# A change to a kernel

A Trainium2 kernel in Tile. Each change is traced through the code before it is run; then its result is given, and at the end why.

## The inputs

From the reference program:

~~~python
D_MODEL = 2048
BATCH = 1
SEQ = 1024
DEPTH = 1
D_MIX = D_MODEL
RET_HEAD_DIM = 128
RET_HEADS = (D_MIX // 2) // RET_HEAD_DIM
RET_WIDTH = RET_HEADS * RET_HEAD_DIM
RET_CHUNK = 128
RET_THETA = 10000.0
RET_DECAY_BASE = 5
GN_EPS = 1e-5
ATT_HEAD_DIM = 128
ATT_HEADS = (D_MIX - RET_WIDTH) // ATT_HEAD_DIM
ATT_KV_HEADS = 2
ATT_WIDTH = ATT_HEADS * ATT_HEAD_DIM
ATT_KV_WIDTH = ATT_KV_HEADS * ATT_HEAD_DIM
WINDOW = 128
ATT_BLOCK = 128
ROPE_THETA = 500000.0
ROPE_DIMS = ATT_HEAD_DIM // 4
NORM_EPS = 1e-6
MASK_VALUE = -1e30
D_IN_PROJ = 4 * RET_WIDTH + 2 * ATT_WIDTH + 2 * ATT_KV_WIDTH
kernel_name = "hybrid_retention_window_gqa_block"
_drawn_inputs = setup_inputs
def setup_inputs(seed: int = 0) -> dict:
    key = jax.random.key(seed)
    ks = jax.random.split(key, 10)
    x = jax.random.normal(ks[0], (BATCH, SEQ, D_MODEL), jnp.float32)
    w_in = jax.random.normal(ks[1], (DEPTH, D_MODEL, D_IN_PROJ), jnp.float32) * (D_MODEL ** -0.5)
    w_out = jax.random.normal(ks[2], (DEPTH, D_MIX, D_MODEL), jnp.float32) * (D_MIX ** -0.5)
    norm_w = 1.0 + 0.01 * jax.random.normal(ks[3], (DEPTH, D_MODEL), jnp.float32)
    exps = RET_DECAY_BASE + jnp.arange(RET_HEADS, dtype=jnp.float32)
    base_logit = jnp.log(2.0 ** exps - 1.0)
    decay_fwd = base_logit[None] + 0.01 * jax.random.normal(ks[4], (DEPTH, RET_HEADS), jnp.float32)
    decay_bwd = base_logit[None] + 0.01 * jax.random.normal(ks[5], (DEPTH, RET_HEADS), jnp.float32)
    gn_w = 1.0 + 0.01 * jax.random.normal(ks[6], (DEPTH, RET_WIDTH), jnp.float32)
    gn_b = 0.01 * jax.random.normal(ks[7], (DEPTH, RET_WIDTH), jnp.float32)
    sink = jax.random.normal(ks[8], (DEPTH, ATT_HEADS), jnp.float32)
    final_norm_w = 1.0 + 0.01 * jax.random.normal(ks[9], (D_MODEL,), jnp.float32)
    return {"x": x, "w_in": w_in, "w_out": w_out, "norm_w": norm_w,
            "decay_fwd": decay_fwd, "decay_bwd": decay_bwd, "gn_w": gn_w, "gn_b": gn_b,
            "sink": sink, "final_norm_w": final_norm_w}
def setup_inputs(seed=0):
    import zlib
    import numpy as np
    out = dict(_drawn_inputs(seed))
    spreads = {}
    factors = {'norm_w': 7.269, 'gn_w': 8.0, 'gn_b': 8.0, 'sink': 8.0, 'final_norm_w': 5.569}
    for name, (base, spread) in spreads.items():
        noise = np.random.default_rng([zlib.crc32(name.encode()), seed]).standard_normal(out[name].shape)
        drawn = base * np.exp(spread * noise) if base else spread * noise
        out[name] = __import__('jax').numpy.asarray(drawn.astype(out[name].dtype))
    for name, factor in factors.items():
        out[name] = (out[name] * factor).astype(out[name].dtype)
    return out
~~~

## The kernel

This version passes the check below. Parts that the changes do not touch are left out, as marked.

~~~python
from collections import deque
from contextlib import ExitStack
import concourse.bass as bass
import concourse.tile as tile
from concourse import mybir
from concourse.masks import make_identity
from concourse._compat import with_exitstack
F32 = mybir.dt.float32
F32R = mybir.dt.float32r
BF16 = mybir.dt.bfloat16
AF = mybir.ActivationFunctionType
ALU = mybir.AluOpType
AX = mybir.AxisListType
PSUM = bass.MemoryType.PSUM
DRAM = bass.MemoryType.DRAM
P = 128
S = 1024
D = 2048
KT = D // P
NT = S // P
HALF = 512
RH = 8
AH = 8
KVH = 2
GN_EPS = 1e-5
NORM_EPS = 1e-6
SCALE = float(P) ** -0.5
M = 4
PRODUCTS = (1, 2, 6, 5, 7, 3, 4)
ON_X = (1, 6, 7, 4)
BLOCKS = {
# ... lines 32 to 34 left out
T_RQ, T_RK, T_RV, T_RG, T_AQ, T_AK, T_AV, T_AG = 0, 8, 16, 24, 32, 40, 42, 44
EARLY = ("akv", "aq0", "aq1", "rk0", "rq0")
LATE = ("rv0", "rk1", "rq1", "rv1")
GATES = ("ag0", "ag1", "rg0", "rg1")
PHASES = ((0, EARLY), (1, EARLY + LATE), (0, LATE + GATES), (1, GATES))
AHEAD = 2
ORDERED = {getattr(mybir.EngineType, n) for n in ("PE", "SP", "Pool", "Activation", "DVE")}
# ... lines 42 to 48 left out
):
    nc = tc.nc
    x, w_in, w_out, out = x[0], w_in[0], w_out[0], out[0]
    const = ctx.enter_context(tc.tile_pool(name="const", bufs=1))
    dram = ctx.enter_context(tc.tile_pool(name="dram", bufs=1, space=DRAM))
    psp = ctx.enter_context(tc.tile_pool(name="psp", bufs=4, space=PSUM))
    def right(name):
        return tc.tile_pool(name=name, bufs=1, reuse_waits="tile", side="right")
    def pj():
        return psp.tile([P, HALF], F32, name="pj", tag="pj", bufs=4)
    def ax():
        return psp.tile([P, HALF], F32, name="ax", tag="ax", bufs=4)
    def low(dst, src, high):
        nc.vector.tensor_tensor(out=dst, in0=src, in1=high.bitcast(F32), op=ALU.subtract)
    def split(dst_h, dst_l, src):
        nc.scalar.copy(out=dst_h, in_=src)
        low(dst_l, src, dst_h)
    def add(dst, a, b):
        nc.vector.tensor_tensor(out=dst, in0=a, in1=b, op=ALU.add)
    def sub(dst, a, b):
        return nc.vector.tensor_tensor(out=dst, in0=a, in1=b, op=ALU.subtract)
    def mm3(po, aH, aL, bH, bL, first=True, last=True, **kw):
        nc.tensor.matmul(po, aH, bH, start=first, stop=False, **kw)
        nc.tensor.matmul(po, aH, bL, start=False, stop=False, **kw)
        nc.tensor.matmul(po, aL, bH, start=False, stop=last, **kw)
    def behind(it, ins):
        if it:
            tc.keep_in_program_order(ins)
    def blk(i, n=1):
        return slice(i * P, (i + n) * P)
    def half(i):
        return slice(i * HALF, (i + 1) * HALF)
    def chunks(t):
        return t.rearrange("p (c e) -> p c e", e=P)
    ctx.enter_context(tc.manual_schedule(engines={mybir.EngineType.PE, mybir.EngineType.SP, mybir.EngineType.Pool}))
    jobs = []
    def start(job):
        if next(job, True) is None:
            jobs.append(job)
    def tick():
        jobs[:] = [j for j in jobs if next(j, True) is None]
    def idle(n):
        for _ in range(n):
            yield
    def together(*parts):
        parts = list(parts)
        while parts:
            parts = [p for p in parts if next(p, True) is None]
            yield
    pr = [dram.tile([P, S], F32, name=f"pr{i}") for i in range(52)]
    mix = [dram.tile([P, S], F32, name=f"mix{i}") for i in range(KT)]
    kept = [{i: dram.tile([P, 2, M, HALF], F32R, name=f"kept{k}_{i}") for i in PRODUCTS} for k in range(2)]
    ident = const.tile([P, P], F32, name="ident")
    make_identity(nc, ident)
    vec_t = const.tile([P, KT + 2 * RH], F32, name="vec_t")
    nw, gw, gb = vec_t[:, 0:KT], vec_t[:, KT:KT + RH], vec_t[:, KT + RH:]
    rms = const.tile([P, NT], F32, name="rms")
    neg_half = const.tile([P, NT], F32, name="neg_half")
    nc.vector.memset(neg_half, -0.5)
    combp = ctx.enter_context(tc.tile_pool(name="comb", bufs=1))
    wp = ctx.enter_context(tc.tile_pool(name="wp", bufs=1))
    w_v = w_in.rearrange("(k p) c -> p k c", p=P)
    def comb_tile(i):
        return combp.tile([P, 2, M, HALF], F32R, name=f"c{i}", tag=f"c{i}")
    def ct():
        return wp.tile([P, HALF], F32, name="ct", tag="ct", bufs=8)
    def operand(src, k0=0, k1=M):
        wH, wL = (wp.tile([P, M, 2 * P], F32R, name=n, tag=n, bufs=AHEAD) for n in ("wH", "wL"))
        split(wH[:, k0:k1], wL[:, k0:k1], src[:, k0:k1])
        return wH, wL
    def quarter(part, b, n, k):
        t = wp.tile([P, M, 2 * P], F32, name=f"a{n}{k}", tag=f"a{n}{k}")
        k0, c0 = (2 * part + k - 1) * M, BLOCKS[b] + 2 * P * (n - 1)
        nc.sync.dma_start(out=t, in_=w_v[:, k0:k0 + M, c0:c0 + 2 * P])
        return t
    QUARTERS = ((1, 1), (1, 2), (2, 1), (2, 2))
    units = [(part, b) for part, blocks in PHASES for b in blocks]
    w_next = {}
    def operands():
        for u in range(len(units)):
            a = dict(w_next)
            if u == 0:
                for (n, k), last in zip(QUARTERS + QUARTERS[:2], (False, False, True, True, True, True)):
                    if (n, k, last) == (1, 1, False):
                        op = operand(a[n, k], 0, 2)
                        yield
                        split(*(t[:, 2:4] for t in op), a[n, k][:, 2:4])
                        yield op
                        continue
                    op = operand(a[n, k])
                    if last:
                        w_next[n, k] = quarter(*units[1], n, k)
                    yield op
                continue
            def then(n, k):
                if u + 1 < len(units):
                    w_next[n, k] = quarter(*units[u + 1], n, k)
                else:
                    place_free(n, k)
            a11, a12, a21, a22 = (a[q] for q in QUARTERS)
            yield operand(a11)
            op = operand(a12)
            s2 = wp.tile([P, M, 2 * P], F32, name="s2", tag="s2")
            behind(clock[0] >= 33, sub(a11, a11, a21))
            sub(s2, a22, a11)
            yield op
            yield operand(s2)
            add(a21, a21, a22)
            op = operand(a21)
            then(2, 1)
            yield op
            op = operand(a11)
            sub(s2, a12, s2)
            then(1, 1)
            if u + 1 < len(units):
                then(1, 2)
            yield op
            op = operand(s2)
            if u + 1 == len(units):
                then(1, 2)
            yield op
            op = operand(a22)
            then(2, 2)
            yield op
    def combine(b11, b12, b21, b22, tmp, sink):
        t = {1: b11, 2: b21, 7: b12, 3: b22}
        def sums():
            t1, t2 = tmp(), tmp()
            sub(t1, b12, b11)
            sub(t2, b22, t1)
            t.update({5: t1, 6: t2, 4: t2})
        def put(i):
            if i == 7:
                sub(b12, b22, b12)
            if i == 4:
                sub(t[4], b21, t[4])
            split(*sink(i), t[i])
        return sums, put
    done, seen = set(), set()
    comb = {}
    stores = []
    def flush():
        for first, dst, t in stores:
            if first:
                nc.sync.dma_start(out=dst, in_=t)
            else:
                nc.gpsimd.dma_start(out=dst, in_=t, accum_op=ALU.add)
        stores.clear()
    def evict(b, i, a, bank, held):
        def store(n, m, t):
            stores.append((b not in seen, pr[BLOCKS[b] // P + 2 * n + a][:, half(m)], t))
        if i in (1, 6, 5, 4):
            t = ct()
            nc.scalar.copy(out=t, in_=bank)
            if i == 4:
                store(1, 0, t)
            else:
                held[i, a] = t
        else:
            t = held.pop(({2: 1, 7: 5, 3: 6}[i], a))
            add(t, bank, t)
            store(*{2: (0, 0), 7: (1, 1), 3: (0, 1)}[i], t)
    ops, ready = operands(), deque()
    unscaled = []
    def prepare():
        if (op := next(ops, None)) is not None:
            ready.append(op)
    def first_block(b, of):
        ops_, t = {}, 0
        for m, order in ((0, QUARTERS), (1, QUARTERS[2:] + QUARTERS[:2])):
            for n, k in order:
                if k == 1:
                    banks = [pj(), pj()]
                if t not in (3, 4):
                    prepare()
                if t not in (4, 5):
                    ops_[n, k] = ready.popleft()
                wH, wL = ops_[n, k]
                for q in range(M):
                    if q == M - 1:
                        flush()
                    for a in range(2):
                        cH, cL = of[k, m]
                        mm3(banks[a], wH[:, q, blk(a)], wL[:, q, blk(a)], cH[:, q], cL[:, q], k == 1 and q == 0, k == 2 and q == M - 1)
                        if k == 2 and q == M - 1:
                            e = ct()
                            nc.scalar.copy(out=e, in_=banks[a])
                            (unscaled if m == 0 else stores).append((True, pr[BLOCKS[b] // P + 2 * (n - 1) + a][:, half(m)], e))
                    advance()
                t += 1
        seen.add(b)
        on_done(0, b)
    def project(on_done, on_free):
        for p, (part, blocks) in enumerate(PHASES):
            for b in blocks:
                if b == blocks[0] and p == 0:
                    first_block(b, quarters)
                    continue
                X, Y = [pj(), pj()], [pj(), pj()]
                held = {}
                for i in PRODUCTS:
                    prepare()
                    wH, wL = ready.popleft()
                    bank, c = (X if i in ON_X else Y), comb[i]
                    for k in range(M):
                        if k == M - 1:
                            flush()
                        for a in range(2):
                            w = blk(a)
                            mm3(bank[a], wH[:, k, w], wL[:, k, w], c[:, 0, k], c[:, 1, k],
                                k == 0 and i in (1, 2, 5), k == M - 1, skip_group_check=True)
                            if k == M - 1:
                                evict(b, i, a, bank[a], held)
# ... lines 262 to 269 left out
    PART = D // 2
    stp_ = ExitStack()
    st = stp_.enter_context(right("st"))
    src0 = st.tile([P, 2, M, S], F32, name="src", tag="src")
    xh = {}
    xs = {}
    for i, of in ((7, [(t, 0) for t in range(4)]), (5, [(t, 1) for t in range(4)]), (6, [(4, 0), (4, 1), (5, 0), (5, 1)]),
                  (4, [(6, 0), (6, 1), (7, 0), (7, 1)])):
        xs[i] = combp.tile([P, 4, PART], F32, name="xt", tag=f"c{i}")
        xh.update({of[j]: xs[i][:, j] for j in range(4)})
    junk = combp.tile([P, 2, PART], BF16, name="junk", tag="c3")
    def load_x(q, t):
        q.dma_start(out=xh[t, 0][:, half(0)], in_=x[blk(t), half(0)])
    def load_xs(dst, t, n, c):
        nc.sync.dma_start(out=dst, in_=x[blk(t, n), c].rearrange("(t p) c -> p t c", p=P))
    ssx = st.tile([P, 3, NT], F32, name="ssx")
    def squares(t, i, act, q=None):
        c, to = slice(0, PART) if q is None else half(q), 2 if i == 1 else q or 0
        if act:
            nc.scalar.activation(out=junk[:, 0, c], in_=xh[t, i][:, c], func=AF.Square, accum_out=ssx[:, to, t:t + 1])
        else:
            nc.vector.tensor_tensor_reduce(out=junk[:, 1, c], in0=xh[t, i][:, c], in1=xh[t, i][:, c], scale=1.0, scalar=0.0,
                                           op0=ALU.mult, op1=ALU.add, accum_out=ssx[:, to, t:t + 1])
    def factors_of(a, b):
        rs, ss = rms[:, a:b], ssx[:, :, a:b]
        if a < 4:
            add(ss[:, 0], ss[:, 0], ss[:, 1])
        nc.vector.scalar_tensor_tensor(out=rs, in0=ss[:, 0], scalar=D * NORM_EPS, in1=ss[:, 2], op0=ALU.add, op1=ALU.add)
        nc.gpsimd.tensor_tensor(out=rs, in0=rs, in1=neg_half[:, a:b], op=ALU.pow)
    def scale_x(t):
        if t == NT - 1:
            nc.scalar.activation(out=xh[t, 0], in_=xh[t, 0], func=AF.Copy, scale=rms[:, t:t + 1])
        else:
            nc.vector.tensor_scalar(out=xh[t, 0], in0=xh[t, 0], scalar1=rms[:, t:t + 1], scalar2=None, op0=ALU.mult)
    def turn(dst, parts, k):
        pt = ax()
        for i, part in enumerate(parts):
            nc.tensor.transpose(pt[:, blk(i)], part, ident)
        nc.scalar.activation(out=dst, in_=pt, func=AF.Copy, scale=nw[:, k:k + 1])
    def turn_x(m, k):
        turn(src0[:, k // M, k % M, half(m)], [xh[4 * m + i, 0][:, blk(k)] for i in range(4)], k)
    def keep(part):
        for i in PRODUCTS:
            for hl in range(2):
                assert held_part[i] == part
                nc.sync.dma_start(out=kept[part][i][:, hl].bitcast(F32), in_=comb[i][:, hl].bitcast(F32))
                yield from idle(6 if part == 0 else 12)
        kept_parts.add(part)
    held_part, kept_parts = {}, set()
    parts = [[], []]
    def parts_of(part, src):
        parts[part] += [combine(*(src[:, s, 2 * j:2 * j + 2, half(m)] for s in range(2) for m in range(2)),
                                lambda: st.tile([P, 2, HALF], F32, name="tt", bufs=4),
                                lambda i, j=j: tuple(comb[i][:, hl, 2 * j:2 * j + 2] for hl in range(2))) for j in range(2)]
    def hold(i, part):
        comb[i] = comb_tile(i)
        held_part[i] = part
    def second_part():
        x2 = x[:, PART:].rearrange("s (h c) -> s h c", h=2)
        src = None
        for j in range(2):
            for m in range(2):
                xp = []
                for t in range(4 * m, 4 * m + 4):
                    xp.append(st.tile([P, 2, 2 * P], F32, name="xp", bufs=4))
                    nc.sync.dma_start(out=xp[-1], in_=x2[blk(t), :, 2 * P * j:2 * P * (j + 1)])
                yield from idle(10)
                for i in range(4):
                    nc.vector.tensor_scalar(out=xp[i], in0=xp[i], scalar1=rms[:, 4 * m + i:4 * m + i + 1], scalar2=None, op0=ALU.mult)
                yield from idle(3)
                if src is None:
                    src = st.tile([P, 2, M, S], F32, name="src", tag="src")
                for s in range(2):
                    for i in range(2):
                        turn(src[:, s, 2 * j + i, half(m)], [xp[t][:, s, blk(i)] for t in range(4)], (2 + s) * M + 2 * j + i)
                        yield
        parts_of(1, src)
        for sums, _ in parts[1]:
            yield from idle(4)
            sums()
    vec = st.tile([KT, P], F32, name="vec")
    all_manual = ExitStack()
    all_manual.enter_context(tc.manual_schedule(engines=ORDERED))
    a11 = w_next[1, 1] = wp.tile([P, M, 2 * P], F32, name="a11", tag="a11")
    def half_of_a11(k0):
        c0 = BLOCKS[units[0][1]]
        nc.sync.dma_start(out=a11[:, k0:k0 + 2], in_=w_v[:, k0:k0 + 2, c0:c0 + 2 * P])
    load_x(nc.sync, 0)
    nc.scalar.dma_start(out=vec, in_=norm_w[0].rearrange("(k p) -> k p", p=P))
    half_of_a11(0)
    load_x(nc.scalar, 1)
    load_x(nc.sync, 2)
    load_x(nc.scalar, 3)
    half_of_a11(2)
    load_xs(xs[7][:, :, half(1)], 0, 4, half(1))
    w_next[1, 2] = quarter(*units[0], 1, 2)
    def load_row(t):
        nc.sync.dma_start(out=xs[6 if t < 6 else 4][:, t % 2 * 2:t % 2 * 2 + 2].rearrange("p a b -> p (a b)"), in_=x[blk(t)])
    load_row(4)
    w_next[2, 1] = quarter(*units[0], 2, 1)
    load_row(5)
    w_next[2, 2] = quarter(*units[0], 2, 2)
    load_row(6)
    load_row(7)
    for t in (0, 2):
        load_xs(xs[5][:, t:t + 2], t, 2, slice(PART, D))
    def rotate(pool, table, sets):
        for m in range(2):
            cs = [pool.tile([P, HALF], F32, name=f"rt{k}") for k in range(2)]
            for k in range(2):
                nc.sync.dma_start(out=cs[k], in_=table[:, k, half(m)])
            for of in sets:
                ts = [pool.tile([P, HALF], F32, name=f"rx{k}") for k in range(2)]
                for t, runs in zip(ts, of):
                    n = runs[0][2]
                    for i, (c, r, _) in enumerate(runs):
                        nc.sync.dma_start(out=t[i * n:(i + 1) * n], in_=pr[c][r:r + n, half(m)])
                yield from idle(5)
                n = of[0][0][2]
                u = slice(0, n * len(of[0]))
                for t, f in zip(ts, cs):
                    behind(True, nc.vector.tensor_tensor(out=t[u], in0=t[u], in1=f[u], op=ALU.mult))
                yield
                add(ts[0][u], ts[0][u], ts[1][u])
                yield from idle(2)
                for i, (c, r, _) in enumerate(of[0]):
                    nc.sync.dma_start(out=pr[c][r:r + n, half(m)], in_=ts[0][i * n:(i + 1) * n])
                yield
    def rotate_att(pool, *sets):
        return rotate(pool, rot_a, [([(c, 0, 32) for c in tiles], [(c, r, 16) for c in tiles for r in (16, 0)]) for tiles in sets])
    def transposed(src):
        for b in range(2):
            pt = ax()
            for t in range(4):
                nc.tensor.transpose(pt[:, blk(t)], src[:, blk(b * 4 + t)], ident)
            yield b, pt
    clock = [0]
    since = {}
    finished = set()
    def needs(*blocks):
        while not all(b in done for b in blocks):
            yield
        while clock[0] < max(since[b] for b in blocks) + 8:
            yield
    def attention():
        with right("att") as att:
            bnd = att.tile([P, 3 * P], F32, name="bnd")
            nc.sync.dma_start(out=bnd, in_=band)
            snk = att.tile([P, AH], F32, name="snk")
            nc.sync.dma_start(out=snk, in_=sink.to_broadcast([P, AH]))
            kv = {}
            def fetch(n, c):
                kv[n] = att.tile([P, S], F32, name="ld", bufs=2)
                nc.sync.dma_start(out=kv[n], in_=pr[c])
            def take_k():
                kv["k"] = kH, kL = [att.tile([P, S], F32R, name="k" + c) for c in "HL"]
                split(kH, kL, kv["ldk"])
            def take_v():
                kv["v"] = vH, vL = [att.tile([P, NT, P], F32R, name="v" + c) for c in "HL"]
                for b, pt in transposed(kv["ldv"]):
                    split(vH[:, 4 * b:4 * b + 4], vL[:, 4 * b:4 * b + 4], chunks(pt))
                    yield
            def heads(i):
                q = att.tile([P, 2, S], F32, name="q")
                for h in range(2):
                    nc.sync.dma_start(out=q[:, h], in_=pr[T_AQ + i + h])
                (kH, kL), (vH, vL) = kv["k"], kv["v"]
                st = {}
                def window(n):
                    return max(n - 1, 0), min(n + 2, NT)
                def queries(n):
                    st["q", n] = qH, qL = [att.tile([P, 2, P], F32R, name="qb" + c, bufs=2) for c in "HL"]
                    split(qH, qL, q[:, :, blk(n)])
                def scores(n):
                    lo, hi = window(n)
                    w = (hi - lo) * P
                    moff = (lo - n + 1) * P
                    qH, qL = st.pop(("q", n))
                    for h in range(2):
                        sp = ax()
                        mm3(sp[:, 0:w], qH[:, h], qL[:, h], kH[:, lo * P:hi * P], kL[:, lo * P:hi * P])
                        st["s", n, h] = s = att.tile([P, 3 * P + 1], F32, name="s", bufs=4)
                        sink_h = snk[:, i + h:i + h + 1]
                        nm = att.tile([P, 1], F32, name="nm", bufs=4)
# ... lines 454 to 457 left out
                        den = att.tile([P, 1], F32, name="den", bufs=4)
                        nc.scalar.activation(out=s[:, 0:w + 1], in_=s[:, 0:w + 1], func=AF.Exp, scale=-1.0, bias=nm, accum_out=den)
                        nc.vector.reciprocal(out=den, in_=den)
                        nc.vector.tensor_scalar(out=s[:, 0:w], in0=s[:, 0:w], scalar1=den, scalar2=None, op0=ALU.mult)
                def turn(n):
                    lo, hi = window(n)
                    st["p", n] = pH, pL = [att.tile([P, 3, 2, P], F32R, name="p" + c) for c in "HL"]
                    for h in range(2):
                        s, pt = st.pop(("s", n, h)), ax()
                        for j in range(hi - lo):
                            nc.tensor.transpose(pt[:, blk(j)], s[:, blk(j)], ident)
                        split(pH[:, 0:hi - lo, h], pL[:, 0:hi - lo, h], chunks(pt[:, 0:(hi - lo) * P]))
                def values(n):
                    lo, hi = window(n)
                    pH, pL = st.pop(("p", n))
                    if n % 2 == 0:
                        st["po"] = ax()
                    po = st["po"].rearrange("p (n h e) -> p n h e", n=2, h=2)
                    for j in range(hi - lo):
                        mm3(po[:, n % 2], vH[:, lo + j], vL[:, lo + j], pH[:, j], pL[:, j], j == 0, j == hi - lo - 1)
                    if n % 2 == 1:
                        nc.scalar.copy(out=q[:, :, blk(n - 1, 2)].rearrange("p h (n e) -> p n h e", n=2), in_=po)
                    if n % 4 == 3:
                        for h in range(2):
# ... lines 482 to 506 left out
            def later():
                yield from needs("aq1")
                yield from rotate_att(att, range(T_AQ + 4, T_AQ + 8))
# ... lines 510 to 522 left out
    lg, qd, kd, cd = (const.tile([P, H2], F32, name=n) for n in ("lg", "qd", "kd", "cd"))
    def decays():
        passing = wp.tile([P, 4 * H2 + 5 + P], F32, name="passing", tag="ct", bufs=8)
        dec, au, az, aq = (passing[:, i * H2:(i + 1) * H2] for i in range(4))
        stp, gn = passing[:, 4 * H2:4 * H2 + 5], passing[0:H2, 4 * H2 + 5:]
        for r0, of in ((0, gn_w), (RH, gn_b)):
# ... lines 529 to 535 left out
        nc.scalar.copy(out=vec_t[:, KT:], in_=pt[:, 0:H2])
# ... lines 537 to 559 left out
    def retention():
        with right("ret") as ret:
            df = ret.tile([P, P], F32, name="df")
            db = ret.tile([P, P], F32, name="db")
# ... lines 564 to 567 left out
            rot = ret.tile([P, 2, S], F32, name="rot")
            HP = P // 2
            def fetch(name, c, h):
                t = ret.tile([P, S], F32, name=name, tag=name)
                nc.sync.dma_start(out=t, in_=pr[c + h])
                beside = []
                def pair(i):
                    beside.append(ret.tile([P, HALF], F32, name="rx", tag="sd" if h == 0 and c == T_RQ else "rx", bufs=2))
                    for r in (0, HP):
                        nc.sync.dma_start(out=beside[i][r:r + HP], in_=pr[c + h][HP - r:P - r, half(i)])
# ... lines 578 to 588 left out
            def fetch_v(h):
                yield from needs("rv" + str(h // 4))
                t = ret.tile([P, S], F32, name="vT", tag="vdq")
                nc.sync.dma_start(out=t, in_=pr[T_RV + h])
                yield from idle(5)
                vs[h] = t
            def next_of(name, c, h):
                if h < RH:
                    yield from idle(2)
                    yield from needs(("rk" if c == T_RK else "rq") + str(h // 4))
                    yield from fetch(name, c, h)
            def head(h):
                dT = ret.tile([P, P], F32, name="dT", tag="dT")
# ... lines 602 to 610 left out
                for b in range(2):
# ... lines 612 to 616 left out
                    sd = ret.tile([P, 4, P], F32, name="sd", tag="sd", bufs=2)
# ... lines 618 to 622 left out
                v = ret.tile([P, NT, P], F32, name="v_tok")
# ... lines 624 to 628 left out
                k_tok = ret.tile([P, NT, P], F32, name="k_tok", tag="y")
# ... lines 630 to 633 left out
                vd = ret.tile([P, NT, 2, P], F32, name="vd", tag="vdq")
# ... lines 635 to 637 left out
                sH, sL = (ret.tile([P, 2 * NT - 2, P], F32R, name="s" + c) for c in "HL")
                prev = None
                def outer(i0):
                    kvp = ax()
                    todo = []
                    for i in range(i0, min(i0 + 2, NT - 1)):
                        for d in range(2):
                            c, to = (NT - 1 - i, NT - 2 - i) if d else (i, i + 1)
                            p = kvp[:, blk(len(todo))]
                            nc.tensor.matmul(p, k_tok[:, c], vd[:, c, d], start=True, stop=True)
                            todo.append((i, d, to, p))
                    return todo
                ahead = outer(0)
                yield
                for i0 in range(2, NT + 2, 2):
                    todo, ahead = ahead, (outer(i0) if i0 < NT else None)
                    for i, d, to, p in todo:
                        if d == 0:
                            cur = ret.tile([P, 2, P], F32, name="st", bufs=2)
                        if i == 0:
                            nc.vector.tensor_copy(out=cur[:, d], in_=p)
                        else:
                            nc.vector.scalar_tensor_tensor(out=cur[:, d], in0=prev[:, d], scalar=cd[:, d * RH + h:d * RH + h + 1],
                                                           in1=p, op0=ALU.mult, op1=ALU.add)
                        split(sH[:, 2 * to + d - 1], sL[:, 2 * to + d - 1], cur[:, d])
                        if d == 1:
                            prev = cur
                    yield
                qhl = ret.tile([P, 2, S], F32R, name="qhl", tag="vdq")
                qH, qL = qhl[:, 0], qhl[:, 1]
                split(qH, qL, qT)
                start(next_of("qT", T_RQ, h + 1))
                y = ret.tile([P, NT, P], F32, name="y", tag="y")
                bn = ret.tile([P, NT, 6], F32, name="bn")
                mv = ret.tile([P, NT, 2], F32, name="mv")
                yield from idle(2)
                def cross(c0):
                    cr = ax().rearrange("p (c d e) -> p c d e", d=2, e=P)
                    for t in range(2):
                        c = c0 + t
                        lo, hi = (1 if c == 0 else 0), (1 if c == NT - 1 else 2)
                        mm3(cr[:, t, lo:hi], qH[:, blk(c)], qL[:, blk(c)], *(s[:, 2 * c + lo - 1:2 * c + hi - 1] for s in (sH, sL)))
                    yield
                    for d in range(2):
# ... lines 682 to 687 left out
                def inner(b):
                    yi = ax()
                    for t in range(4):
                        nc.tensor.matmul(yi[:, blk(t)], sds[b][:, t], v[:, 4 * b + t], start=True, stop=True)
                    nc.scalar.copy(out=y[:, 4 * b:4 * b + 4], in_=chunks(yi))
                    yield
                yield from inner(0)
# ... lines 695 to 701 left out
            def normed(h, y, bn, mv):
# ... lines 703 to 707 left out
                rs = ret.tile([P, NT], F32, name="rstd")
                nc.vector.tensor_scalar(out=rs, in0=mv[:, :, 1], scalar1=GN_EPS, scalar2=None, op0=ALU.add)
                nc.gpsimd.tensor_tensor(out=rs, in0=rs, in1=neg_half, op=ALU.pow)
                yield from idle(2)
# ... lines 712 to 724 left out
                yield
                for dst, yo in outs:
                    nc.sync.dma_start(out=dst, in_=yo)
                finished.add(h)
            def heads():
# ... lines 730 to 744 left out
    def advance():
        clock[0] += 1
        if clock[0] == 33:
            all_manual.close()
        tick()
    parts_of(0, src0)
    quarters = {}
    def turn_and_split(s, k, t):
        turn_x(1, s * M + k)
        split(t[:, 0, k], t[:, 1, k], src0[:, s, k, half(1)])
    def rounded(s, k, pt):
        nc.scalar.activation(out=comb[s + 1][:, 0, k], in_=pt, func=AF.Copy, scale=nw[:, s * M + k:s * M + k + 1])
    def left_over(s, k, pt):
        t = comb[s + 1]
        nc.vector.scalar_tensor_tensor(out=t[:, 1, k], in0=pt, scalar=nw[:, s * M + k:s * M + k + 1], in1=t[:, 0, k].bitcast(F32),
                                       op0=ALU.mult, op1=ALU.subtract)
    def keep_bank(s, k, pt):
        to, w = src0[:, s, k, half(0)], nw[:, s * M + k:s * M + k + 1]
        if k % 2:
            nc.scalar.activation(out=to, in_=pt, func=AF.Copy, scale=w)
        else:
            nc.vector.tensor_scalar(out=to, in0=pt, scalar1=w, scalar2=None, op0=ALU.mult)
    def rest_of_first():
        yield
        for k in range(M):
            yield
            pt = ax()
            for t in range(4):
                nc.tensor.transpose(pt[:, blk(t)], xh[t, 0][:, blk(M + k)], ident)
            for read in (rounded, keep_bank, left_over) if k % 2 else (rounded, left_over, keep_bank):
                read(1, k, pt)
            squares(k, 0, k % 2 == 0, 1)
    def sums_of_x():
        ready = {8: (4, 6), 11: (6, 8), 17: (0, 4)}
        both = {5: 4, 7: 5, 8: 6, 10: 7}
        second = {13: 0, 14: 1, 15: 2, 16: 3}
        scaled = {9: (4,), 11: (5,), 12: (6, 7)}
        for n in range(1, 18):
            yield
            if n in ready:
                factors_of(*ready[n])
            if n in both:
                squares(both[n], 0, True)
                squares(both[n], 1, False)
            for t in scaled.get(n, ()):
                scale_x(t)
            if n in second:
                squares(second[n], 1, n < 15)
    def scale_first():
        factors, rows = ct(), ct()
        nc.vector.tensor_copy(out=chunks(factors), in_=rms[:, 0:4].rearrange("p (t o) -> p t o", o=1).broadcast_to([P, 4, P]))
        yield from idle(2)
        pt = ax()
        for t in range(4):
            nc.tensor.transpose(pt[:, blk(t)], factors[:, blk(t)], ident)
        nc.scalar.copy(out=rows, in_=pt)
        yield
        def scale(t):
            nc.vector.tensor_tensor(out=t, in0=t, in1=rows, op=ALU.mult)
        for s in range(2):
            for k in range(M):
                scale(src0[:, s, k, half(0)])
                if k % 2:
                    yield
        yield from idle(31 - clock[0])
        for first, dst, e in unscaled:
            scale(e)
            stores.append((first, dst, e))
            yield
    def rest_of_x():
        yield from idle(15)
        b12 = combp.tile([P, 2, M, HALF], F32R, name="b12", tag="c7")
        for s in range(2):
            if s == 1:
                hold(3, 0)
            t = comb[3] if s else b12
            quarters[s + 1, 1] = t[:, 0], t[:, 1]
            for k in range(M):
                turn_and_split(s, k, t)
                if (s, k) == (0, 3):
                    start(scale_first())
                yield
        yield from idle(23 - clock[0])
        for i in (1, 2):
            for _, put in parts[0]:
                put(i)
                yield
        yield from idle(31 - clock[0])
        for sums, _ in parts[0]:
            sums()
            yield
        for i in (6, 5, 7, 4):
            hold(i, 0)
            yield from idle({6: 31, 5: 37, 7: 42, 4: 48}[i] - clock[0])
            for _, put in parts[0]:
                put(i)
                yield
        start(keep(0))
        start(second_part())
        yield from idle(60)
        start(decays())
    pts = [ax() for k in range(M)]
    idling = pj()
    def turn_ident(n):
        for _ in range(n):
            nc.tensor.matmul(idling[:, 0:P], ident, ident, start=True, stop=True)
    for i in (1, 2):
        hold(i, 0)
        quarters[i, 0] = comb[i][:, 0], comb[i][:, 1]
    turn_ident(8)
    for t in range(4):
        for k in range(M):
            nc.tensor.transpose(pts[k][:, blk(t)], xh[t, 0][:, blk(k)], ident)
        if t == 0:
            squares(t, 0, True, 0)
            pv = pj()
            nc.tensor.transpose(pv[:, 0:KT], vec, ident[0:KT, 0:KT])
            nc.scalar.copy(out=vec_t[:, 0:KT], in_=pv[:, 0:KT])
            nc.vector.tensor_scalar(out=nw, in0=nw, scalar1=D ** 0.5, scalar2=None, op0=ALU.mult)
        if t == 1:
            squares(t, 0, False, 0)
            prepare()
        turn_ident(2)
    for k in range(M):
        rounded(0, k, pts[k])
        left_over(0, k, pts[k])
        if k == 1:
            prepare()
    for k in range(M):
        keep_bank(0, k, pts[k])
    for t in (2, 3):
        squares(t, 0, t == 2, 0)
    for job in (rest_of_first(), rest_of_x(), sums_of_x()):
        start(job)
    to_load = deque()
    def reload(part):
        yield
        while to_load:
            i = to_load.popleft()
            for hl in range(2):
                nc.sync.dma_start(out=comb[i][:, hl].bitcast(F32), in_=kept[part][i][:, hl].bitcast(F32))
                yield from idle(3)
# ... lines 887 to 904 left out
    def on_done(p, b):
        if b in done:
            since.setdefault(b, clock[0])
        if p == 1 and b == "akv":
            start(attention())
        if p == 2 and b == "rq1":
            start(residual())
    GROUPS = D // HALF
    OUT = ((0, 0), (0, 1), (1, 0), (1, 1))
    res = [dram.tile([P, D], F32, name=f"res{t}") for t in range(NT)]
# ... lines 915 to 919 left out
    def residual():
        for t in range(NT):
            nc.sync.dma_start(out=res[t], in_=x[blk(t)])
            yield from idle(12)
    PLACES = {(1, 1): (("wp", "a21"), ("wp", "a11")), (1, 2): (("wo", "r0"), ("wo", "r1")),
              (2, 1): (("wp", "a12"), ("wp", "s2")), (2, 2): (("wp", "a22"), ("wo", "r2"))}
    wo_next = {q: [None, None] for q in QUARTERS}
    def half_quarter(u, n, k, j, place):
        part, pair = OUT[u]
        pool, tag = place[j]
        t = pools[pool].tile([P, 2, HALF], F32, name=tag, tag=tag)
        k0 = (RH if part == 0 else 0) + (k - 1) * M + 2 * j
        nc.sync.dma_start(out=t, in_=wo_v[:, k0:k0 + 2, half(2 * pair + n - 1)])
        return t
    def place_free(n, k):
        for q, j in {(2, 1): (((1, 1), 0),), (1, 1): (((1, 1), 1),), (1, 2): (((2, 1), 0), ((2, 1), 1)), (2, 2): (((2, 2), 0),)}[n, k]:
            wo_next[q][j] = half_quarter(0, *q, j, PLACES[q])
    def wide(src):
        wH, wL = (wp.tile([P, 2, HALF], F32R, name=n, tag=n, bufs=AHEAD) for n in ("wH", "wL"))
        split(wH, wL, src)
        return wH, wL
    def out_operands():
        at = dict(PLACES)
        for u in range(len(OUT)):
            a11, a12, a21, a22 = (list(wo_next[q]) for q in QUARTERS)
            def then(n, k, j, place):
                if u + 1 < len(OUT):
                    wo_next[n, k][j] = half_quarter(u + 1, n, k, j, place)
            for j in range(2):
                yield wide(a11[j])
            for j in range(2):
                op = wide(a12[j])
                sub(a11[j], a11[j], a21[j])
                add(a21[j], a21[j], a22[j])
                sub(a22[j], a22[j], a11[j])
                yield op
            for j in range(2):
                yield wide(a22[j])
            if u == len(OUT) - 1:
                again = combp.tile([P, 2, 2, HALF], F32, name="again", tag="c1")
# ... lines 960 to 962 left out
                for j in range(2):
                    op = wide(a11[j])
                    sub(a12[j], a12[j], a22[j])
                    yield op
# ... lines 967 to 969 left out
                final = combp.tile([P, 2, 2, 2, HALF], F32R, name="final", tag="c1")
                for j in range(2):
                    split(final[:, 0, j], final[:, 1, j], a12[j])
                yield op
                yield wide(a21[1])
# ... lines 975 to 981 left out
            for j in range(2):
                op = wide(a11[j])
                then(1, 1, j, at[1, 1])
                sub(a12[j], a12[j], a22[j])
# ... lines 986 to 995 left out
            at = {(1, 1): at[1, 1], (1, 2): at[2, 2], (2, 1): at[1, 2], (2, 2): at[2, 1]}
    def all_operands(first):
        yield from first
        yield from out_operands()
# ... lines 1000 to 1002 left out
    def gating():
        pools["wo"] = wo = wo_.enter_context(right("wo"))
        def first_of_out():
            yield from idle(30)
            for j in range(2):
                wo_next[1, 2][j] = half_quarter(0, 1, 2, j, PLACES[1, 2])
                yield from idle(4)
            wo_next[2, 2][1] = half_quarter(0, 2, 2, 1, PLACES[2, 2])
        start(first_of_out())
        sty = sty_.enter_context(right("sty"))
        def operand_tiles(part, gates):
            yield from needs(gates[0])
            src = sty.tile([P, 2, M, S], F32, name="ysrc", tag="ysrc")
            tt = [sty.tile([P, 2, HALF], F32, name="yt", tag=f"yt{j}") for j in range(2)]
            places = [t.rearrange("p a b -> p (a b)") for t in tt] + [wo.tile([P, S], F32, name="g", tag="g")]
            todo, mixed = deque(), []
            def mix_in():
                d, g = todo.popleft()
                nc.scalar.activation(out=g, in_=g, func=AF.Silu)
                nc.vector.tensor_tensor(out=d, in0=d, in1=g, op=ALU.mult)
                mixed.append(d)
# ... lines 1024 to 1039 left out
            def put(i, j):
                b11, b12, b21, b22 = (src[:, s, 2 * j:2 * j + 2, half(m)] for s in range(2) for m in range(2))
                if i == 6:
                    sub(b11, b12, b11)
                    sub(tt[j], b22, b11)
                if i == 7:
                    sub(b12, b22, b12)
                if i == 4:
                    sub(tt[j], b21, tt[j])
                split(*(comb[i][:, hl, 2 * j:2 * j + 2] for hl in range(2)), {1: b11, 2: b21, 6: tt[j], 5: b11, 7: b12, 3: b22, 4: tt[j]}[i])
            def puts():
                for i in PRODUCTS:
                    while i not in free or len(mixed) < (M if i == 1 else 2 * M):
                        yield
                    for j in range(2):
                        put(i, j)
                        yield
                    placed.add((part, i))
# ... lines 1058 to 1063 left out
        pools["fw"] = fw = op.tile([P, D], F32, name="fw")
        pools["ssq"] = op.tile([P, NT, GROUPS], F32, name="ssq")
# ... lines 1066 to 1068 left out
    def prefill(u, n, m):
        for t in range(M):
            if (n, m) == (1, 1):
                e = ct()
            else:
                e = pools["op"].tile([P, HALF], F32, name="r", tag=f"r{n}{m}{t}")
            rt[u, n, m, t] = e
            nc.sync.dma_start(out=e, in_=res[4 * (m - 1) + t][:, half(2 * OUT[u][1] + n - 1)])
    at_now, later = [0], []
    def after(steps, what, *args):
        later.append((at_now[0] + steps, what, args))
        later.sort(key=lambda e: e[0])
    def due(every=False):
        while later and (every or later[0][0] <= at_now[0]):
            _, what, args = later.pop(0)
            what(*args)
    def summed(u, n, m, t):
        r, tt, g = rt[u, n, m, t], 4 * (m - 1) + t, 2 * OUT[u][1] + n - 1
# ... lines 1087 to 1089 left out
        junk = op.tile([P, HALF], BF16, name="junk", bufs=1)
        if whole:
            rs = op.tile([P, 1], F32, name="rs", bufs=4)
# ... lines 1093 to 1106 left out
    def weighted(r, tt, g, last):
        op, fw, ssq = (pools[n] for n in ("op", "fw", "ssq"))
        nc.vector.tensor_tensor(out=r, in0=r, in1=fw[:, half(g)], op=ALU.mult)
        if last:
            part[tt] = op.tile([P, 1], F32, name="part", bufs=8)
            nc.vector.tensor_reduce(out=part[tt], in_=ssq[:, tt, 0:3], axis=AX.X, op=ALU.add)
            nc.vector.tensor_scalar(out=part[tt], in0=part[tt], scalar1=NORM_EPS, scalar2=None, op0=ALU.add)
    def finish(rs, r, r1, tt, g):
        g1 = 4 * OUT[3][1] + 1 - g
        fw, row = pools["fw"], rows_a[tt]
        nc.vector.scalar_tensor_tensor(out=row[:, half(g)], in0=r, scalar=rs, in1=fw[:, half(g)], op0=ALU.mult, op1=ALU.mult)
        nc.vector.tensor_scalar(out=row[:, half(g1)], in0=r1, scalar1=rs, scalar2=None, op0=ALU.mult)
        nc.scalar.mul(row[:, PAIR0], row[:, PAIR0], rs)
        if tt == NT - 1:
            nc.scalar.dma_start(out=out[blk(tt), PAIR0], in_=row[:, PAIR0])
            nc.sync.dma_start(out=out[blk(tt), D // 2:], in_=row[:, D // 2:])
        else:
            nc.sync.dma_start(out=out[blk(tt)], in_=row)
    PAIR0 = slice(0, D // 2)
    FIRST_OF = {2: 1, 7: 5, 3: 6}
    LAST = ((1,), (2,), (6,), (7,), (4,), (5, 3))
    ENDS = {False: (2, 7, 3, 4), True: (2, 4, 5, 3)}
    TO = {1: (1, 1), 2: (1, 1), 6: (1, 2), 3: (1, 2), 5: (2, 2), 7: (2, 2), 4: (2, 1)}
# ... lines 1130 to 1147 left out
    for u in range(len(OUT)):
        X, Y = ([b() for t in range(M)] for b in ((ax, pj) if u % 2 == 0 else (pj, ax)))
        held = {}
        if u >= 2:
            prefill(u, 1, 1)
        for group in LAST if u == 3 else [(i,) for i in PRODUCTS]:
# ... lines 1154 to 1188 left out
            if u == 3 and i in (2, 6, 7, 4):
                ra = combp.tile([P, 2, D], F32, name="ra", tag=f"c{i}")
# ... lines 1191 to 1196 left out
def _tables():
    import numpy as np
    f32 = np.float32
    def angles(half, theta):
        inv = (np.float64(theta) ** (-np.arange(half) / half)).astype(f32)
        a = (inv[:, None] * np.arange(S, dtype=f32)[None, :]).astype(np.float64)
        return np.cos(a).astype(f32), np.sin(a).astype(f32)
    def rotation(half, theta):
        c, s = angles(half, theta)
        t = np.stack([np.concatenate([c, c]), np.concatenate([-s, s])], 1)
        return np.tile(t, (P // (2 * half), 1, 1))
# ... lines 1208 to 1218 left out
_INS = ["x", "w_in", "w_out", "norm_w", "decay_fwd", "decay_bwd", "gn_w", "gn_b", "sink", "final_norm_w"]
_OUTS = [((1, S, D), "float32")]
def kernel(**inputs):
# ... lines 1222 to 1230 left out
    for name, v in given.items():
        a = _np.ascontiguousarray(v)
        arrays[f"in_{name}_dram"] = a
        args.append(nc.dram_tensor(f"in_{name}_dram", a.shape, _mybir.dt.from_np(a.dtype), kind="ExternalInput").ap())
    for i, (shape, dtype) in enumerate(_OUTS):
        dt = _mybir.dt.from_np(_np.dtype(dtype))
        args.append(nc.dram_tensor(f"out_{i}_dram", shape, dt, kind="ExternalOutput").ap())
# ... lines 1238 to 1242 left out
~~~

## The check

Each version is built for the chip and then run in the instruction-level simulator with its race detector on. The run must end, and the outputs must be finite and agree with the reference within bounds. A version can fail by a data race, a semaphore race, a deadlock, NaN or inf, wrong values, a read of memory that it has not written, or a refusal by the build. The simulator fills memory that was never written with NaN and refuses most reads of bytes that still belong to an earlier tile. Tile gives a tile its slot at its first write; tiles of one tag take their slots in the order in which the code first writes them, while other ready work may be reordered; a deadlock over slots is found when the kernel is built. The race detector takes semaphore waits and drains, with what follows from them, as order. Queue order serves between TensorE's matmuls and transposes, except in the row-tile case below; on another engine it does not order a compute instruction's write after an earlier compute instruction's read, whatever the distance. It also counts as data races, when nothing orders them, two engines on one PSUM bank and 32-partition quadrant, reads included; two matmuls from different row tiles of one tiling mode into one bank and quadrant; and two Pool instructions in which different Q7 cores both read or both write the same 16 partitions, the cores being counted from each operand's start partition. A wait on an engine's compute instruction covers its earlier compute instructions. Most reads of SBUF or PSUM bytes last written under another tensor's name are refused, padding included.

## Change 1, to the kernel above

~~~diff
--- before.py
+++ after.py
@@ -129,13 +129,7 @@
             a = dict(w_next)
             if u == 0:
                 for (n, k), last in zip(QUARTERS + QUARTERS[:2], (False, False, True, True, True, True)):
-                    if (n, k, last) == (1, 1, False):
-                        op = operand(a[n, k], 0, 2)
-                        yield
-                        split(*(t[:, 2:4] for t in op), a[n, k][:, 2:4])
-                        yield op
-                        continue
-                    op = operand(a[n, k])
+                    op = operand(a[n, k], 0, 2 if (n, k, last) == (1, 1, False) else M)
                     if last:
                         w_next[n, k] = quarter(*units[1], n, k)
                     yield op
@@ -219,7 +213,7 @@
             for n, k in order:
                 if k == 1:
                     banks = [pj(), pj()]
-                if t not in (3, 4):
+                if t not in (0, 3, 4):
                     prepare()
                 if t not in (4, 5):
                     ops_[n, k] = ready.popleft()
@@ -278,10 +272,11 @@
         xs[i] = combp.tile([P, 4, PART], F32, name="xt", tag=f"c{i}")
         xh.update({of[j]: xs[i][:, j] for j in range(4)})
     junk = combp.tile([P, 2, PART], BF16, name="junk", tag="c3")
-    def load_x(q, t):
-        q.dma_start(out=xh[t, 0][:, half(0)], in_=x[blk(t), half(0)])
-    def load_xs(dst, t, n, c):
-        nc.sync.dma_start(out=dst, in_=x[blk(t, n), c].rearrange("(t p) c -> p t c", p=P))
+    def load_xs(q, dst, t, n, c):
+        q.dma_start(out=dst, in_=x[blk(t, n), c].rearrange("(t p) c -> p t c", p=P))
+    def load_first(q, t, c):
+        c = blk(2 * c, 2)
+        load_xs(q, xs[7][:, t:t + 2, c], t, 2, c)
     ssx = st.tile([P, 3, NT], F32, name="ssx")
     def squares(t, i, act, q=None):
         c, to = slice(0, PART) if q is None else half(q), 2 if i == 1 else q or 0
@@ -354,14 +349,14 @@
     def half_of_a11(k0):
         c0 = BLOCKS[units[0][1]]
         nc.sync.dma_start(out=a11[:, k0:k0 + 2], in_=w_v[:, k0:k0 + 2, c0:c0 + 2 * P])
-    load_x(nc.sync, 0)
+    load_first(nc.sync, 0, 0)
     nc.scalar.dma_start(out=vec, in_=norm_w[0].rearrange("(k p) -> k p", p=P))
     half_of_a11(0)
-    load_x(nc.scalar, 1)
-    load_x(nc.sync, 2)
-    load_x(nc.scalar, 3)
+    load_first(nc.scalar, 2, 0)
+    load_first(nc.sync, 0, 1)
+    load_first(nc.scalar, 2, 1)
     half_of_a11(2)
-    load_xs(xs[7][:, :, half(1)], 0, 4, half(1))
+    load_xs(nc.sync, xs[7][:, :, half(1)], 0, 4, half(1))
     w_next[1, 2] = quarter(*units[0], 1, 2)
     def load_row(t):
         nc.sync.dma_start(out=xs[6 if t < 6 else 4][:, t % 2 * 2:t % 2 * 2 + 2].rearrange("p a b -> p (a b)"), in_=x[blk(t)])
@@ -371,8 +366,6 @@
     w_next[2, 2] = quarter(*units[0], 2, 2)
     load_row(6)
     load_row(7)
-    for t in (0, 2):
-        load_xs(xs[5][:, t:t + 2], t, 2, slice(PART, D))
     def rotate(pool, table, sets):
         for m in range(2):
             cs = [pool.tile([P, HALF], F32, name=f"rt{k}") for k in range(2)]
@@ -764,10 +757,26 @@
             nc.scalar.activation(out=to, in_=pt, func=AF.Copy, scale=w)
         else:
             nc.vector.tensor_scalar(out=to, in0=pt, scalar1=w, scalar2=None, op0=ALU.mult)
+    def first_of_first(c):
+        for t in range(4):
+            for k in (2 * c, 2 * c + 1):
+                nc.tensor.transpose(pts[k][:, blk(t)], xh[t, 0][:, blk(k)], ident)
+        if c == 0:
+            prepare()
+        else:
+            split(*(t[:, 2:4] for t in ops_of_a11), a11[:, 2:4])
+        for k in (2 * c, 2 * c + 1):
+            rounded(0, k, pts[k])
+            left_over(0, k, pts[k])
+        for k in (2 * c, 2 * c + 1):
+            keep_bank(0, k, pts[k])
     def rest_of_first():
         yield
+        first_of_first(1)
         for k in range(M):
             yield
+            if k == 1:
+                prepare()
             pt = ax()
             for t in range(4):
                 nc.tensor.transpose(pt[:, blk(t)], xh[t, 0][:, blk(M + k)], ident)
@@ -775,12 +784,16 @@
                 read(1, k, pt)
             squares(k, 0, k % 2 == 0, 1)
     def sums_of_x():
-        ready = {8: (4, 6), 11: (6, 8), 17: (0, 4)}
+        ready = {8: (4, 6), 11: (6, 8), 19: (0, 4)}
         both = {5: 4, 7: 5, 8: 6, 10: 7}
-        second = {13: 0, 14: 1, 15: 2, 16: 3}
+        first = {11: (0, 1), 12: (2,), 14: (3,)}
+        second = {15: 0, 16: 1, 17: 2, 18: 3}
         scaled = {9: (4,), 11: (5,), 12: (6, 7)}
-        for n in range(1, 18):
+        for n in range(1, 20):
             yield
+            if n == 9:
+                for t in (0, 2):
+                    load_xs(nc.sync, xs[5][:, t:t + 2], t, 2, slice(PART, D))
             if n in ready:
                 factors_of(*ready[n])
             if n in both:
@@ -788,9 +801,15 @@
                 squares(both[n], 1, False)
             for t in scaled.get(n, ()):
                 scale_x(t)
+            for t in first.get(n, ()):
+                squares(t, 0, n < 14, 0)
             if n in second:
-                squares(second[n], 1, n < 15)
+                squares(second[n], 1, n == 18)
+                if n == 18:
+                    start(scale_first())
     def scale_first():
+        yield
+        yield
         factors, rows = ct(), ct()
         nc.vector.tensor_copy(out=chunks(factors), in_=rms[:, 0:4].rearrange("p (t o) -> p t o", o=1).broadcast_to([P, 4, P]))
         yield from idle(2)
@@ -812,7 +831,7 @@
             stores.append((first, dst, e))
             yield
     def rest_of_x():
-        yield from idle(15)
+        yield from idle(14)
         b12 = combp.tile([P, 2, M, HALF], F32R, name="b12", tag="c7")
         for s in range(2):
             if s == 1:
@@ -821,8 +840,6 @@
             quarters[s + 1, 1] = t[:, 0], t[:, 1]
             for k in range(M):
                 turn_and_split(s, k, t)
-                if (s, k) == (0, 3):
-                    start(scale_first())
                 yield
         yield from idle(23 - clock[0])
         for i in (1, 2):
@@ -851,29 +868,14 @@
     for i in (1, 2):
         hold(i, 0)
         quarters[i, 0] = comb[i][:, 0], comb[i][:, 1]
-    turn_ident(8)
-    for t in range(4):
-        for k in range(M):
-            nc.tensor.transpose(pts[k][:, blk(t)], xh[t, 0][:, blk(k)], ident)
-        if t == 0:
-            squares(t, 0, True, 0)
-            pv = pj()
-            nc.tensor.transpose(pv[:, 0:KT], vec, ident[0:KT, 0:KT])
-            nc.scalar.copy(out=vec_t[:, 0:KT], in_=pv[:, 0:KT])
-            nc.vector.tensor_scalar(out=nw, in0=nw, scalar1=D ** 0.5, scalar2=None, op0=ALU.mult)
-        if t == 1:
-            squares(t, 0, False, 0)
-            prepare()
-        turn_ident(2)
-    for k in range(M):
-        rounded(0, k, pts[k])
-        left_over(0, k, pts[k])
-        if k == 1:
-            prepare()
-    for k in range(M):
-        keep_bank(0, k, pts[k])
-    for t in (2, 3):
-        squares(t, 0, t == 2, 0)
+    turn_ident(6)
+    pv = pj()
+    nc.tensor.transpose(pv[:, 0:KT], vec, ident[0:KT, 0:KT])
+    nc.scalar.copy(out=vec_t[:, 0:KT], in_=pv[:, 0:KT])
+    nc.vector.tensor_scalar(out=nw, in0=nw, scalar1=D ** 0.5, scalar2=None, op0=ALU.mult)
+    turn_ident(2)
+    first_of_first(0)
+    ops_of_a11 = ready[0]
     for job in (rest_of_first(), rest_of_x(), sums_of_x()):
         start(job)
     to_load = deque()
~~~

### Trace

1. The hunks, in diff order.
 - `operands`: at `u == 0` the first op splits `a11[:, 0:2]` only and yields once (tags wH, wL).
 - `first_block`: `prepare()` is also skipped at t = 0.
 - `load_x` becomes `load_first`, which uses `load_xs(q, ...)` and writes `xs[7]` (tag c7) two rows by 256 columns at a time. The two `xs[5]` loads leave the preamble.
 - `first_of_first(c)` is new: transposes into `pts` (ax banks), the split of `a11[:, 2:4]`, and the comb[1] writes and banks kept in `src0`.
 - `rest_of_first` calls `first_of_first(1)` and prepares at k == 1.
 - `sums_of_x` runs n = 1..19, loads `xs[5]` at 9, squares the first halves at 11, 12 and 14, squares the second halves at 15 to 18, and starts `scale_first` at 18.
 - `scale_first` gains two yields. `rest_of_x` idles 14 instead of 15.
 - The preamble of transposes, squares and splits is replaced by `first_of_first(0)`.

2. Does the op count still match? `first_of_first(0)` prepares the a11 op, so `ready[0]` exists for `ops_of_a11`. At t = 0 nothing is prepared and that op is popped. `rest_of_first` prepares (1,2) at tick 3, inside t = 0 (four advances). At t = 1 (2,1) is prepared and (1,2) popped. From there the sequence equals the old one. (2,1) needs the first wH slot, and its split is emitted after all t = 0 matmuls. Count and slots agree.

3. Are wH and comb[1] quarters 2 and 3 written before use? q = 0 reads quarter 0. The advance after it is tick 1, where `rest_of_first`, already at its first yield, runs `first_of_first(1)`: `split(*(t[:, 2:4] for t in ops_of_a11), a11[:, 2:4])` and `rounded`/`left_over` for k = 2, 3. q = 2 comes two advances into t = 0. The writes precede the reads in program order under the same tiles, so Tile supplies the waits.

4. `load_first` shapes: `blk(2 * c, 2)` is 256 columns, and `xs[7][:, t:t + 2, c]` is [128, 2, 256], matching the rearranged source. Calls (0,0), (2,0), (0,1), (2,1) cover rows 0..3, columns 0..511; the following load covers 512..1023. Every `xh[t, 0]` byte for t < 4 is written.

5. ax banks: `pts` takes four slots, two first written before the block and two at tick 1. The next `ax()` is at tick 2, and `keep_bank(0, 0, pts[0])` is already emitted. No cycle there.

6. Now the clock of the jobs. `start` advances a generator to its first yield. `sums_of_x` yields before each body, so body n runs in tick n. `idle(14)` yields its first at `start`, its fourteenth in tick 13, and returns in tick 14. So `rest_of_x` makes `b12` in tick 14; with 15 it was tick 15. Jobs are started as `(rest_of_first(), rest_of_x(), sums_of_x())`, and `tick` keeps that order, so within tick 14 `rest_of_x` is emitted ahead of `sums_of_x`.

7. Who still holds tag c7 at tick 14? `xs[7]` has tag c7 with `combp` at bufs=1, and `xh[0..3, 0]` are its slices. `b12 = combp.tile(..., tag="c7")` gets that slot at its first write and must wait until all accessors of `xs[7]` are done. Old accessors ended early: first-half squares before the block, the rest by tick 5. The new ones are `first = {11: (0, 1), 12: (2,), 14: (3,)}`. At n = 14, `squares(t, 0, n < 14, 0)` with t = 3 takes the `act` False branch: a DVE `tensor_tensor_reduce` reading `xh[3, 0][:, half(0)]`, that is, `xs[7]`.

8. Emission in tick 14, then:
 - `turn_and_split(0, 0, b12)`: four transposes, an Act activation into `src0`, then `split`: Act `copy` into `b12[:, 0, 0]` and DVE `tensor_tensor` into `b12[:, 1, 0]`.
 - Afterwards, DVE `tensor_tensor_reduce` reading `xs[7]`.

9. Could the scheduler hoist the reduce? `all_manual.enter_context(tc.manual_schedule(engines=ORDERED))` covers PE, SP, Pool, Activation and DVE, and closes only at `clock[0] == 33`. At tick 14 DVE runs in the written order. The Act copy needs the c7 slot, the slot needs the reduce, the reduce stands behind the DVE subtraction on DVE, and the subtraction reads the high part that the Act copy writes (and itself writes `b12`). The Trainium skill describes ScalarE and VectorE as strict FIFO queues, so nothing at run time breaks the circle either. This is a closed cycle over a slot.

10. The same tie on c3. s = 0 occupies ticks 14 to 17, so `hold(3, 0)` and the first write of comb[3] fall in tick 18. `junk` has tag c3 and is written by `squares(second[n], 1, n == 18)` in tick 18, an Act instruction, emitted after `rest_of_x`. Its Act `copy` into comb[3] comes first on Act and waits for a release that needs the later Act square. That is a second cycle. With a start one tick later both orders would be right, at 15 against 14 and 19 against 18.

11. Remaining places. `xs[5]` is loaded at 9 and first read at 15; c5 is next taken by `hold(5, 0)` in the thirties. `scale_first` is started in tick 18 and, being appended while `tick` iterates, takes its second yield in the same tick. In tick 19 it follows `factors_of(0, 4)`, so `rms[:, 0:4]` is written first. Its scalings of `src0` fall in ticks 22 to 25, each one tick ahead of the matching `put` in 23 to 26. `ssx` slots for t = 0..3 are all written by tick 18, before 19.

12. Weighing: the ops, shapes and scaling order hold. The slot cycle on c7 is met first, on every schedule, because both engines are in manual order; the c3 cycle would follow. The forecast is that the build reports a deadlock over the c7 slot. Left-out lines of `project` and `gating` come later and do not touch this.

Verdict before the run: it deadlocks (chance of passing: 4 in 100).

### Result

The version deadlocked.

~~~text
DeadlockException: Deadlock detected!
Tile b12_424 (needed by I-431, InstTensorCopy from kernel.py::64) is waiting for a slot of tag 'c7' of pool 'comb' (bufs=1); all of that tag's slots are held by xt_166.
Tile a11_539 (needed by I-540, InstDMACopy from kernel.py::122) is waiting for a slot of tag 'a11' (without tag= or offset=, a tile's tag is its name) of pool 'wp' (bufs=1); all of that tag's slots are held by a11_175.
If the tiles on a line above must be live at the same time, raise bufs= for their tag or give some of them another tag.
  line 1240, in kernel: with _tile.TileContext(nc) as tc:
~~~

## Trying a fix

Steps 6 to 9 found it: `b12_424` waits for tag `c7` (bufs=1), held by `xt_166`, the tile `xs[7]`; the `a11_539` line is a consequence. A repair can put `b12` after tick 14 and `comb[3]` after tick 18 (step 10); `idle(15)` supplies both.

~~~diff
--- before.py
+++ after.py
@@ -832,5 +832,5 @@
             yield
     def rest_of_x():
-        yield from idle(14)
+        yield from idle(15)
         b12 = combp.tile([P, 2, M, HALF], F32R, name="b12", tag="c7")
         for s in range(2):
~~~

`b12` is now first written in tick 15, after the last square on `xs[7]`, and `comb[3]` in tick 19, after the last use of `junk`. The matmuls of t = 4 start after tick 16 and those of t = 5 after tick 20, so each quarter is written first. The eight turns end in tick 22, and the puts still start in 23. A second fault hidden in the new preamble remains the main risk. Chance of passing: 88 in 100.

The patched version passed the check.

The run confirms that a start in tick 15 ends the deadlock and that no further fault shows in the check; the patched version was not run on a chip. The patch cures the fault and gives up only the one-tick-earlier start of `rest_of_x`. Putting `sums_of_x()` before `rest_of_x()` in the job tuple would also issue both late uses first; no run tested it. The run did not test the `c7` and `c3` orders separately.

## Why change 1 failed

The rule is that the last use of a single-slot tile must not stand, through queue order or through data, behind an instruction that waits for that slot; under manual order the scheduler cannot move the use ahead. It comes from the code and the message. Before the change the last read of `xs[7]` fell by tick 5, and `b12` came in tick 15; `junk` was last used in tick 16, and `comb[3]` came in tick 19.

On a chip. The build stops while the instructions are being ordered, so no program exists and nothing reaches a chip.

The trace in hindsight. The forecast was right. Steps 6 to 9 decided it: the tick of `b12`, the later place of the last `xs[7]` read in that same tick, and the manual order on Activation and DVE.

In the patched version too the scalings of `src0` fall in ticks 22 to 25, since `sums_of_x` still starts `scale_first` in tick 18, and the puts in 23 to 26, since `idle(23 - clock[0])` absorbs the later start of `rest_of_x`.

The message settles the `c7` cycle. It does not name the one on `c3`, which step 10 derived, and no run shows that one alone. Step 10's remark on a start one tick later agrees with the run of the patched version, which moves both first writes behind the late uses and passes.

To carry over. When a change moves uses of a single-slot tile later, or the next tile of its tag earlier, write down the tick and the place within that tick of the last use and of the next tile's first write. Under manual order, check that the use does not stand behind that write, either in its own engine's queue or through an instruction that needs what the write produces. Issuing the use first is the simple way to ensure it.
